# A change to a kernel

A Trainium2 kernel in Tile. Each change is traced through the code before it is run; then its result is given, and at the end why.

## The inputs

From the reference program:

~~~python
D_MODEL = 1024
BATCH = 1
SEQ = 256
DEPTH = 2
BRANCH_WIDTH = D_MODEL // 2
N_BRANCHES = 3
A_HEAD_DIM = 64
A_HEADS = BRANCH_WIDTH // A_HEAD_DIM
IDX_HEADS = 4
IDX_DIM = 64
INDEX_TOPK = 256
B_HEAD_DIM = 64
B_HEADS = BRANCH_WIDTH // B_HEAD_DIM
C_HEAD_DIM = 128
C_HEADS = BRANCH_WIDTH // C_HEAD_DIM
CONV_WIDTH = 4
DELTA_CHUNK = 64
Q_BLOCK = 128
ROPE_THETA = 500000.0
ROT_DIM = A_HEAD_DIM // 4
FFN_DIM = 2 * D_MODEL
NORM_EPS = 1e-6
L2_EPS = 1e-6
IN_SIZES = (
    A_HEADS * A_HEAD_DIM,
    A_HEAD_DIM,
    A_HEAD_DIM,
    IDX_HEADS * IDX_DIM,
    IDX_DIM,
    IDX_HEADS,
    3 * BRANCH_WIDTH,
    B_HEADS,
    3 * BRANCH_WIDTH,
    BRANCH_WIDTH,
    C_HEADS,
    C_HEADS,
    N_BRANCHES * D_MODEL,
)
IN_DIM = 7636
kernel_name = 'hybrid_dsa_fox_gdn_macaron'
_drawn_inputs = setup_inputs
def setup_inputs(seed: int = 0) -> dict:
    key = jax.random.key(seed)
    ks = jax.random.split(key, 24)
    f32 = jnp.float32
    def nrm(k, shape, scale):
        return jax.random.normal(k, shape, f32) * scale
    def gain(k, shape):
        return 1.0 + 0.02 * jax.random.normal(k, shape, f32)
    dt = jnp.exp(jax.random.uniform(ks[10], (DEPTH, C_HEADS), f32, np.log(0.001), np.log(0.1)))
    return {
        'x': nrm(ks[0], (BATCH, SEQ, D_MODEL), 1.0),
        'ffn1_norm': gain(ks[1], (DEPTH, D_MODEL)),
        'ffn1_w_in': nrm(ks[2], (DEPTH, D_MODEL, 2 * FFN_DIM), D_MODEL ** -0.5),
        'ffn1_w_out': nrm(ks[3], (DEPTH, FFN_DIM, D_MODEL), FFN_DIM ** -0.5),
        'mix_norm': gain(ks[4], (DEPTH, D_MODEL)),
        'w_in': nrm(ks[5], (DEPTH, D_MODEL, IN_DIM), D_MODEL ** -0.5),
        'b_gate': nrm(ks[6], (DEPTH, N_BRANCHES * D_MODEL), 0.1),
        'b_forget': 3.0 + nrm(ks[7], (DEPTH, B_HEADS), 0.5),
        'conv_w': nrm(ks[8], (DEPTH, CONV_WIDTH, 3 * BRANCH_WIDTH), CONV_WIDTH ** -0.5),
        'a_log': jnp.log(jax.random.uniform(ks[9], (DEPTH, C_HEADS), f32, 1.0, 16.0)),
        'dt_bias': dt + jnp.log(-jnp.expm1(-dt)),
        'delta_norm': gain(ks[11], (DEPTH, C_HEAD_DIM)),
        'w_branch_a': nrm(ks[12], (DEPTH, BRANCH_WIDTH, D_MODEL), BRANCH_WIDTH ** -0.5),
        'w_branch_b': nrm(ks[13], (DEPTH, BRANCH_WIDTH, D_MODEL), BRANCH_WIDTH ** -0.5),
        'w_branch_c': nrm(ks[14], (DEPTH, BRANCH_WIDTH, D_MODEL), BRANCH_WIDTH ** -0.5),
        'w_out': nrm(ks[15], (DEPTH, D_MODEL, D_MODEL), D_MODEL ** -0.5),
        'ffn2_norm': gain(ks[16], (DEPTH, D_MODEL)),
        'ffn2_w_in': nrm(ks[17], (DEPTH, D_MODEL, 2 * FFN_DIM), D_MODEL ** -0.5),
        'ffn2_w_out': nrm(ks[18], (DEPTH, FFN_DIM, D_MODEL), FFN_DIM ** -0.5),
        'final_norm': gain(ks[19], (D_MODEL,)),
    }
def setup_inputs(seed=0):
    import zlib
    import numpy as np
    out = dict(_drawn_inputs(seed))
    spreads = {}
    factors = {'ffn1_norm': 2.71, 'delta_norm': 5.07, 'ffn2_norm': 4.522, 'final_norm': 2.841}
    for name, (base, spread) in spreads.items():
        noise = np.random.default_rng([zlib.crc32(name.encode()), seed]).standard_normal(out[name].shape)
        drawn = base * np.exp(spread * noise) if base else spread * noise
        out[name] = jnp.asarray(drawn.astype(out[name].dtype))
    for name, factor in factors.items():
        out[name] = (out[name] * factor).astype(out[name].dtype)
    return out
~~~

## The kernel

This version passes the check below. Parts that the changes do not touch are left out, as marked.

~~~python
from contextlib import ExitStack
import numpy as np
import concourse.bass as bass
import concourse.tile as tile
from concourse import mybir
from concourse._compat import with_exitstack
F32 = mybir.dt.float32
F32R = mybir.dt.float32r
AF = mybir.ActivationFunctionType
OP = mybir.AluOpType
AX = mybir.AxisListType
P = 128
D = 1024
T = 256
KD = D // P
DEPTH = 2
FFN = 2 * D
BW = D // 2
CD = 128
EPS = 1e-6
L2_EPS = 1e-6
NEG = -1e30
GONE = -3e38
TOPK = T // 4
UK = 2
UN = 512
SCOLS = 468
S_IQ, S_IK, S_AK, S_AV, S_IW, S_BF, S_CB, S_CA = 0, 256, 320, 384, 448, 452, 460, 464
LEVELS = (16,)
C_ID, C_TRI, C_MASK, C_MASKT, C_LVL = 0, 128, 384, 640, 768
C_ROPE = C_LVL + 128 * len(LEVELS)
C_SEL = C_ROPE + 32
C_D16 = C_SEL + 10
C_O16 = C_D16 + 128
C_E16 = C_O16 + 128
N_CONST = C_E16 + 16
P_NORM, P_CONV = 0, 24
N_PAR = 72
R_DN, R_ALOG, R_DT, R_BF = 0, 128, 132, 136
N_ROW = 144
LOG1P = [1.0 / (2 * i + 1) for i in range(9)]
CP = 0.6
CADD = 1
SEQ = (("g", 0), ("g", 1), ("b", 0), ("g", 2), ("b", 1), ("b", 2))
PACE = 0.6
OFF = 1000
EOFF = 1000
GD = 3.0
LIM = 3.0
class Engine:
    def __init__(self, emit, engine, fixed, per):
        self.emit, self.engine, self.fixed, self.per, self.t = emit, engine, fixed, per, 0.0
    def __getattr__(self, name):
        f = getattr(self.engine, name)
        def call(*args, **kw):
            aps = [a for a in (*args, *kw.values()) if hasattr(a, "shape")]
            n = max(int(np.prod(a.shape[1:])) for a in aps)
# ... lines 58 to 68 left out
class Emit:
# ... lines 70 to 77 left out
        self.V = Engine(self, nc.vector, 0.07, 0.00104)
        self.S = Engine(self, nc.scalar, 0.1, 0.00083)
        self.G = Engine(self, nc.gpsimd, 0.1, 0.0022)
        self.tasks = []
        self.raw, self.parts = {}, {}
        self.dma_i = self.split_i = self.used = 0
    def issue_dma(self):
        i = self.dma_i
        if i < len(self.units):
            ap, n = self.units[i]
            r = self.raw_pool.tile([P, UK, UN], F32, name=f"raw{i}", tag="raw")
            self.nc.sync.dma_start(r[:, :, :n], ap)
            self.raw[i] = r
            self.dma_i += 1
    def split(self):
# ... lines 93 to 97 left out
        hi = self.hl_pool.tile([P, UK, UN], F32R, name=f"hi{i}", tag="hi")
        lo = self.hl_pool.tile([P, UK, UN], F32R, name=f"lo{i}", tag="lo")
        with self.tc.high_priority(offset=OFF):
            self.S.activation(hi[:, :, :n], r[:, :, :n], AF.Copy)
            self.V.tensor_tensor(lo[:, :, :n], r[:, :, :n], hi.bitcast(F32)[:, :, :n], op=OP.subtract)
        self.parts[i] = (hi, lo)
        self.split_i += 1
        self.issue_dma()
    def next_unit(self):
        while self.split_i < min(self.used + self.n_hl, len(self.units)):
            self.split()
        self.used += 1
        return self.parts.pop(self.used - 1)
    def mm(self, out, lhsT, rhs, start=True, stop=True, cost=0.218):
        self.nc.tensor.matmul(out, lhsT, rhs, start=start, stop=stop, skip_group_check=True)
        self.t += cost
    def tr(self, out, in_, ident):
        self.nc.tensor.transpose(out, in_, ident)
        self.t += 0.11
    def add(self, gen, rank=0, pace=PACE):
        task = [self.t, gen, self.t, rank, pace]
        self.tasks.append(task)
        self.tasks.sort(key=lambda a: a[3])
        return task
    def run(self, gen):
        task = self.add(gen)
        self.step(task)
        return task
    def step(self, task):
        self.fin, self.chain, self.last = self.t, self.t, None
        try:
            d = next(task[1]) or 0.0
            task[2] = max(task[2], self.fin + 0.25) + d
            task[0] = self.t + task[4] * max(task[2] - self.t, 0.0)
        except StopIteration:
            self.tasks = [a for a in self.tasks if a is not task]
    def live(self, task):
        return any(a is task for a in self.tasks)
    def tick(self):
        for task in list(self.tasks):
            if max(self.V.t, self.S.t) > self.t + self.limit:
                return
            if task[0] <= self.t and self.live(task):
                self.step(task)
    def finish(self, task):
        while self.live(task):
            self.step(task)
    def finish_all(self):
        while self.tasks:
            self.step(min(self.tasks, key=lambda a: a[0]))
@with_exitstack
def trunk_kernel(ctx: ExitStack, tc: tile.TileContext, x, consts, par, rows, bgate, fnorm,
# ... lines 150 to 153 left out
    cp = ctx.enter_context(tc.tile_pool(name="cp", bufs=1))
    rawp = ctx.enter_context(tc.tile_pool(name="rawp", bufs=4))
    hlp = ctx.enter_context(tc.tile_pool(name="hlp", bufs=3))
    wk = ctx.enter_context(tc.tile_pool(name="wk", bufs=2))
    dp = ctx.enter_context(tc.tile_pool(name="dp", bufs=2, space=bass.MemoryType.DRAM))
    ps = ctx.enter_context(tc.tile_pool(name="ps", bufs=4, space=bass.MemoryType.PSUM))
    pa = ctx.enter_context(tc.tile_pool(name="pa", bufs=2, space=bass.MemoryType.PSUM))
    pc = ctx.enter_context(tc.tile_pool(name="pc", bufs=2, space=bass.MemoryType.PSUM))
# ... lines 162 to 178 left out
    E = Emit(tc, rawp, hlp, units, 4, 3)
    V, S, G = E.V, E.S, E.G
    xs = cp.tile([P, 2, D], F32, name="xs")
    for tb in range(2):
        nc.sync.dma_start(xs[:, tb, :], x[tb])
    cst = cp.tile([P, N_CONST], F32, name="cst")
    nc.scalar.dma_start(cst, consts)
    prm = cp.tile([P, DEPTH, N_PAR], F32, name="prm")
    nc.scalar.dma_start(prm, par)
    for _ in range(4):
        E.issue_dma()
    row = cp.tile([P, DEPTH, N_ROW], F32, name="row")
    nc.scalar.dma_start(row, bass.AP(tensor=rows.tensor, offset=rows.offset,
                                     ap=[[0, P], [N_ROW, DEPTH], [1, N_ROW]]))
    ident = cst[:, C_ID:C_ID + P]
    tri1 = cst[:, C_TRI:C_TRI + 2 * P]
    ones = cst[:, C_TRI + P:C_TRI + 2 * P]
    mask = cst[:, C_MASK:C_MASK + 2 * P]
    maskT = cst[:, C_MASKT:C_MASKT + P]
    mhalf = cp.tile([P, 8], F32, name="mhalf")
    V.memset(mhalf, -0.5)
    phalf = cp.tile([P, 8], F32, name="phalf")
    V.memset(phalf, 0.5)
    has_m = any(p == "m" for p, _ in phases)
    if has_m:
        ohr = cp.tile([P, 8], F32R, name="ohr")
        V.tensor_copy(ohr, cst[:, C_SEL + 2:C_SEL + 10])
    def k4(name, dt=F32):
        return wk.tile([P, 1024], dt, name=name, tag="k4", bufs=21)
    def ktiles(name, n):
        return [v3(k4(name, F32R), 4) for _ in range(n)]
    def kt(s, k, n=1):
        return s[k // 4][:, k % 4, :] if n == 1 else s[k // 4][:, k % 4:k % 4 + n, :]
    def kt32(s, k, n=1):
        a = s[k // 4].bitcast(F32)
        return a[:, k % 4, :] if n == 1 else a[:, k % 4:k % 4 + n, :]
    def v3(t, a):
        return t.rearrange("p (a b) -> p a b", a=a)
    def sumsq(ssq, n):
        for tb in range(2):
            sq = wk.tile([P, 512], F32, name="sq", tag="k2", bufs=6)
            S.activation(sq, xs[:, tb, n * 512:(n + 1) * 512], AF.Square,
                                 accum_out=ssq[:, tb, n:n + 1])
    def rms(ssq):
        r = wk.tile([P, 2], F32, name="rstd", tag="rstd", bufs=2)
        V.tensor_tensor(r, ssq[:, :, 0], ssq[:, :, 1], op=OP.add)
        V.tensor_scalar(r, r, 1.0 / D, EPS, op0=OP.mult, op1=OP.add)
        G.tensor_tensor(out=r, in0=r, in1=mhalf[:, :2], op=OP.pow)
        return r
    def x_half(nrm, n, xh, xl, ssq):
        sumsq(ssq, n)
        yield
        for j in range(2):
            pt = (pa if j else pc).tile([P, 2, T], F32, name="xt", tag="s")
# ... lines 233 to 236 left out
            for i in range(2):
# ... lines 238 to 240 left out
                V.scalar_tensor_tensor(kt(xl, k), pt[:, i, :], gain, kt32(xh, k),
                                               op0=OP.mult, op1=OP.subtract)
    def new_xt():
        xh, xl = ktiles("xh", 2), ktiles("xl", 2)
        ssq = wk.tile([P, 2, 2], F32, name="ssq", tag="ssq", bufs=2)
        return xh, xl, ssq
    def form_a(pt, sh, sl, ks, wh, wl, n, first, last):
        for tb in range(2):
            t0 = tb * P
            for i in range(UK):
                k = ks + i
                a, b = first and i == 0, last and i == UK - 1
                E.mm(pt[tb][:, :n], kt(sh, k)[:, t0:t0 + P], wh[:, i, :n], a, False, 0.216)
                E.mm(pt[tb][:, :n], kt(sh, k)[:, t0:t0 + P], wl[:, i, :n], False, False, 0.216)
                E.mm(pt[tb][:, :n], kt(sl, k)[:, t0:t0 + P], wh[:, i, :n], False, b, 0.216)
                E.tick()
    def form_b(pt, sh, sl, ks, wh, wl, first, last):
        for m in range(4):
            o = pt[m // 2][:, (m % 2) * T:(m % 2 + 1) * T]
            m0 = m * P
            for i in range(UK):
                k = ks + i
                a, b = first and i == 0 and m % 2 == 0, last and i == UK - 1
                E.mm(o, wh[:, i, m0:m0 + P], kt(sh, k), a, False, 0.109)
                E.mm(o, wh[:, i, m0:m0 + P], kt(sl, k), False, False, 0.109)
                E.mm(o, wl[:, i, m0:m0 + P], kt(sh, k), False, b, 0.109)
            E.tick()
    def banks(name):
        return [ps.tile([P, 512], F32, name=name, tag="mm") for _ in range(2)]
    def gemm(sh, sl, form, n=UN, need=()):
        pt = banks("pt")
        for u in range(KD // UK):
            wh, wl = E.next_unit()
            for uu, task in need:
                if uu == u:
                    E.finish(task)
            if form == "a":
                form_a(pt, sh, sl, u * UK, wh, wl, n, u == 0, u == KD // UK - 1)
            else:
                form_b(pt, sh, sl, u * UK, wh, wl, u == 0, u == KD // UK - 1)
        return pt
    def ffn_act(pt, c, rs, hh, hl):
        h = []
        for tb in range(2):
            th = wk.tile([P, T], F32, name="th", tag="k1", bufs=5)
            S.activation(th, pt[tb][:, :T], AF.Tanh, scale=rs[:, 2 + tb:3 + tb])
            a = wk.tile([P, T], F32, name="ha", tag="k1", bufs=5)
            V.scalar_tensor_tensor(a, th, 1.0, pt[tb][:, :T], op0=OP.add, op1=OP.mult)
            b = wk.tile([P, T], F32, name="hb", tag="k1", bufs=5)
# ... lines 290 to 292 left out
        tp = (pa if c % 2 else pc).tile([P, 2, T], F32, name="hT", tag="s")
# ... lines 294 to 296 left out
        S.activation(kt(hh, 2 * c, 2), tp, AF.Copy)
        V.tensor_tensor(kt(hl, 2 * c, 2), tp, kt32(hh, 2 * c, 2), op=OP.subtract)
    def norm_gain(i, l):
        return prm[:, l, P_NORM + 8 * i:P_NORM + 8 * (i + 1)]
    def next_norm(pi):
        if pi + 1 < len(phases):
            p, l = phases[pi + 1]
            return norm_gain({"f1": 0, "m": 1, "f2": 2}[p], l)
        return None
    def ffn(pi, st):
# ... lines 307 to 311 left out
        for c in range(8):
            need = [(0, tasks[0]), (2, tasks[1])] if c == 0 else ()
            pt = gemm(xh, xl, "a", need=need)
            if c == 0:
                r = rms(ssq)
                rs = wk.tile([P, 6], F32, name="rs", tag="rs")
# ... lines 318 to 325 left out
                wh, wl = E.next_unit()
                E.finish(htask[u])
                form_a(pt, hh, hl, u * UK, wh, wl, UN, u == 0, u == 7)
            for tb in range(2):
                xn = xs[:, tb, n * 512:(n + 1) * 512]
                V.scalar_tensor_tensor(xn, pt[tb], 0.5, xn, op0=OP.mult, op1=OP.add)
            if nxt is not None:
                ntasks.append(E.run(x_half(nxt, n, new[0], new[1], new[2])))
            else:
                sumsq(new[2], n)
        return (*new, ntasks)
    def k2(name):
        return wk.tile([P, 512], F32, name=name, tag="k2", bufs=6)
    def tiny(name, n, bufs=2):
        return wk.tile([P, n], F32, name=name, tag="t_" + name, bufs=bufs)
    def rows_bc(r, name):
        pt = pa.tile([P, 512], F32, name="bc", tag="s")
        for tb in range(2):
            E.tr(pt[:, tb * P:(tb + 1) * P], r[:, tb:tb + 1].to_broadcast([P, P]), ident)
        o = wk.tile([P, T], F32, name=name, tag=name, bufs=1)
        S.activation(o, pt[:, :T], AF.Copy)
        return o
    def conv_evac(pt, xpad, rbc):
        for j in range(2):
            V.tensor_tensor(xpad[:, 2 * j:2 * j + 2, 3:], v3(pt[j], 2),
                                    rbc[:, None, :].to_broadcast([P, 2, T]), op=OP.mult)
    def conv(xpad, cw, blk, fm):
        f = v3(fm, 4)
        for m in range(4):
            w = lambda i: cw[:, 4 * (blk + m) + i:4 * (blk + m) + i + 1]
            S.activation(f[:, m, :], xpad[:, m, 0:T], AF.Copy, scale=w(0))
            for i in range(1, 4):
# ... lines 358 to 360 left out
        for j in range(2):
            s = slice(j * 512, (j + 1) * 512)
            th = k2("cth")
            S.activation(th, fm[:, s], AF.Tanh)
            V.scalar_tensor_tensor(fm[:, s], th, 1.0, fm[:, s], op0=OP.add, op1=OP.mult)
            yield
    def gates_small(l, sm, gd):
        rw = row[:, l]
        bc = lambda a, b: rw[:, None, a:b].to_broadcast([P, 2, b - a])
        z = tiny("z", 24)
        zv = v3(z, 2)
        V.tensor_tensor(zv[:, :, :8], sm[:, :, S_BF:S_BF + 8], bc(R_BF, R_BF + 8), op=OP.add)
        V.tensor_tensor(zv[:, :, 8:], sm[:, :, S_CA:S_CA + 4], bc(R_DT, R_DT + 4), op=OP.add)
        V.tensor_scalar(zv[:, :, :8], zv[:, :, :8], -1.0, None, op0=OP.mult)
        e = tiny("e", 24)
        V.scalar_tensor_tensor(e, z, -1.0, z, op0=OP.mult, op1=OP.max)
        S.activation(e, e, AF.Exp, scale=-1.0)
        bt = gd["beta"] = tiny("beta", 8)
        S.activation(v3(bt, 2), sm[:, :, S_CB:S_CB + 4], AF.Tanh, scale=0.5)
        ea = tiny("ea", 4)
        S.activation(ea, rw[:, R_ALOG:R_ALOG + 4], AF.Exp)
        V.tensor_scalar(bt, bt, 1.0, 0.5, op0=OP.add, op1=OP.mult)
        s = tiny("s", 24)
        V.tensor_scalar(s, e, 2.0, None, op0=OP.add)
        V.reciprocal(s, s)
        V.tensor_tensor(s, s, e, op=OP.mult)
        s2 = tiny("s2", 24)
        V.tensor_tensor(s2, s, s, op=OP.mult)
        p = tiny("p", 24)
        V.tensor_scalar(p, s2, LOG1P[-1], None, op0=OP.mult)
        for c in LOG1P[-2:0:-1]:
            V.scalar_tensor_tensor(p, p, c, s2, op0=OP.add, op1=OP.mult)
        V.scalar_tensor_tensor(p, p, 1.0, s, op0=OP.add, op1=OP.mult)
        V.tensor_scalar(z, z, 0.0, None, op0=OP.max)
        V.scalar_tensor_tensor(p, p, 2.0, z, op0=OP.mult, op1=OP.add)
        pv = v3(p, 2)
        lf = gd["lf"] = tiny("lf", 256, 1)
        V.tensor_scalar(lf.rearrange("p (t a h) -> p t a h", t=2, a=16),
                                pv[:, :, None, :8].to_broadcast([P, 2, 16, 8]), -1.0, None, op0=OP.mult)
        g = tiny("g", 8)
        V.scalar_tensor_tensor(v3(g, 2), pv[:, :, 8:], -1.0, ea[:, None, :].to_broadcast([P, 2, 4]),
                                       op0=OP.mult, op1=OP.mult)
        yield GD
        pt = pc.tile([P, 512], F32, name="gc", tag="s")
        E.mm(pt[:, 0:8], tri1[:, :P], g, True, True)
        E.mm(pt[:, 8:12], ones, g[:, 0:4], False, True)
        gc, ngc = gd["gc"], gd["ngc"] = tiny("gc", 12), tiny("ngc", 8)
        V.tensor_copy(gc, pt[:, 0:12])
        V.tensor_scalar(ngc, gc[:, :8], -1.0, None, op0=OP.mult)
        eg = gd["eg"] = tiny("eg", 12)
        S.activation(eg, gc, AF.Exp)
        kd = gd["kdec"] = tiny("kdec", 4)
        V.tensor_tensor(kd, gc[:, 8:12], gc[:, 0:4], op=OP.subtract)
        S.activation(kd, kd, AF.Exp)
    def branch_c(l, qkv, gd, hh, hl, need):
# ... lines 416 to 418 left out
        q4, kk4, vv4 = v3(fq, 4), v3(fk, 4), v3(fv, 4)
        ssk = tiny("ssk", 8)
        eT = []
        for t in range(2):
            pt = pc.tile([P, 512], F32, name="gr", tag="s")
            for h in range(4):
                E.tr(pt[:, h * P:(h + 1) * P], gd["gc"][:, 4 * t + h:4 * t + h + 1].to_broadcast([P, P]), ident)
            e = k2("eT")
            V.tensor_tensor(v3(e, 4), v3(pt, 4), maskT[:, None, :].to_broadcast([P, 4, P]), op=OP.add)
            for h in range(4):
                c = 4 * t + h
# ... lines 430 to 432 left out
            yield
        nT, wT = k4("nT"), k4("wT")
        sc = tiny("sc", 8)
        junk = tiny("junk", P)
        for t in range(2):
            for hp in range(2):
                pt = pc.tile([P, 2, 2, P], F32, name="gq", tag="s")
# ... lines 440 to 447 left out
                                                   accum_out=ssk[:, c:c + 1])
                c = 4 * t + 2 * hp
                s = sc[:, c:c + 2]
                V.tensor_scalar(ssk[:, c:c + 2], ssk[:, c:c + 2], L2_EPS, None, op0=OP.add)
                V.reciprocal(s, ssk[:, c:c + 2])
                V.tensor_tensor(s, s, gd["beta"][:, c:c + 2], op=OP.mult)
                for i in range(2):
                    ee = eT[t][:, (2 * hp + i) * P:(2 * hp + i + 1) * P]
                    for j, dst in ((0, nT), (1, wT)):
                        V.scalar_tensor_tensor(dst[:, (c + i) * P:(c + i + 1) * P], pt[:, i, j, :],
                                                       sc[:, c + i:c + i + 1], ee, op0=OP.mult, op1=OP.mult)
                yield
        rk = tiny("rk", 8)
        G.tensor_tensor(out=rk, in0=ssk, in1=phalf, op=OP.pow)
        kdf = tiny("kdf", 4)
        V.tensor_tensor(kdf, gd["kdec"], sc[:, :4], op=OP.mult)
        aq = tiny("aq", 8)
        for t in range(2):
            pt = pc.tile([P, 512], F32, name="qt", tag="s")
            for h in range(4):
                E.tr(pt[:, h * P:(h + 1) * P], q4[:, h, t * P:(t + 1) * P], ident)
            for h in range(4):
                c = 4 * t + h
                S.activation(junk, pt[:, h * P:(h + 1) * P], AF.Square, accum_out=aq[:, c:c + 1])
            yield
        V.tensor_scalar(aq, aq, L2_EPS, CD * EPS, op0=OP.add, op1=OP.mult)
        rv, kd = k4("rv"), k2("kd")
        for t in range(2):
            pt = pc.tile([P, 512], F32, name="vt", tag="s")
            for h in range(4):
                E.tr(pt[:, h * P:(h + 1) * P], vv4[:, h, t * P:(t + 1) * P], ident)
            for h in range(4):
                c = 4 * t + h
                S.activation(rv[:, c * P:(c + 1) * P], pt[:, h * P:(h + 1) * P], AF.Copy,
                                     scale=rk[:, c:c + 1])
            yield
        pt = pc.tile([P, 512], F32, name="kt", tag="s")
        for h in range(4):
            E.tr(pt[:, h * P:(h + 1) * P], kk4[:, h, 0:P], ident)
        for h in range(4):
            S.activation(kd[:, h * P:(h + 1) * P], pt[:, h * P:(h + 1) * P], AF.Copy, scale=kdf[:, h:h + 1])
        yield
        Z, X, T1 = k4("Z"), k4("X"), k4("T1")
        half = lambda a, t: a[:, t * 512:(t + 1) * 512]
        nd, nb, zc = k4("nd"), [k4("nb") for _ in range(2)], tiny("zc", P, 1)
        for t in range(2):
            V.tensor_tensor(v3(half(nd, t), 4), v3(half(nT, t), 4),
                            cst[:, None, C_O16:C_O16 + P].to_broadcast([P, 4, P]), op=OP.mult)
        cp16 = tiny("cp16", P, 1)
        V.tensor_reduce(v3(cp16, 8), nd.rearrange("p (q k r) -> p q r k", q=8, k=8), axis=AX.X, op=OP.add)
        G.tensor_copy(v3(zc, 8), cst[:, None, C_E16:C_E16 + 16].to_broadcast([P, 8, 16]))
        dr = dp.tile([P, P], F32, name="dr", tag="dr")
        nc.sync.dma_start(dr, cp16)
        for i in range(2):
            nc.sync.dma_start(nb[i], bass.AP(tensor=dr.tensor, offset=dr.offset + i * 1024,
                                               ap=[[2048, 8], [0, 16], [1, 1024]]))
        yield 4.0
        zv = v3(zc, 8)
        tmp = tiny("ztmp", P, 1)
        for m in range(15):
            k = 15 - m
            G.tensor_tensor(out=v3(tmp, 8)[:, :, :k], in0=nb[m // 8].rearrange("p (m q r) -> p m q r", m=8, q=8)[:, m % 8, :, m + 1:],
                            in1=zv[:, :, m:m + 1].to_broadcast([P, 8, k]), op=OP.mult)
            G.tensor_tensor(out=zv[:, :, m + 1:], in0=zv[:, :, m + 1:], in1=v3(tmp, 8)[:, :, :k], op=OP.subtract)
            if m % 4 == 3:
                yield
        for t in range(2):
            V.tensor_tensor(half(Z, t).rearrange("p (q k r) -> p q k r", q=4, k=8),
                            zv[:, 4 * t:4 * t + 4, None, :].to_broadcast([P, 4, 8, 16]),
                            cst[:, None, C_D16:C_D16 + P].rearrange("p o (k r) -> p o k r", k=8).to_broadcast([P, 4, 8, 16]),
                            op=OP.mult)
            V.transpose(half(X, t), half(Z, t))
        for t in range(2):
            pt = pc.tile([P, 512], F32, name="t1", tag="s")
            for h in range(4):
                c = 4 * t + h
                E.mm(pt[:, h * P:(h + 1) * P], nT[:, c * P:(c + 1) * P], X[:, c * P:(c + 1) * P])
            V.tensor_tensor(v3(half(T1, t), 4), v3(pt, 4),
                            cst[:, None, C_LVL:C_LVL + P].to_broadcast([P, 4, P]), op=OP.mult)
            yield
        for t in range(2):
            pt = pc.tile([P, 512], F32, name="dz", tag="s")
            for h in range(4):
                c = 4 * t + h
                E.mm(pt[:, h * P:(h + 1) * P], T1[:, c * P:(c + 1) * P], Z[:, c * P:(c + 1) * P])
            V.tensor_tensor(half(Z, t), half(Z, t), pt, op=OP.subtract)
            V.transpose(half(X, t), half(Z, t))
            yield
        nv, xv, zv8, tv = v3(nT, 8), v3(X, 8), v3(Z, 8), v3(T1, 8)
        for b in (32, 64):
            tops = range(0, P, 2 * b)
            for src in range(2):
                for r0 in tops:
                    top, bot = slice(r0, r0 + b), slice(r0 + b, r0 + 2 * b)
                    pt = pc.tile([P, 512], F32, name="lv", tag="s")
# ... lines 543 to 553 left out
            if b == 32:
                pt = pc.tile([P, 512], F32, name="xz", tag="s")
# ... lines 556 to 559 left out
                yield
        vh, o = T1, X
        St = k2("St")
        def solve(t):
            pt = pc.tile([P, 512], F32, name="vh", tag="s")
            for h in range(4):
                c = 4 * t + h
                E.mm(pt[:, h * P:(h + 1) * P], Z[:, c * P:(c + 1) * P], rv[:, c * P:(c + 1) * P])
            S.activation(half(vh, t), pt, AF.Copy)
        def wv(t):
            pt = pc.tile([P, 512], F32, name="wv", tag="s")
            for h in range(4):
                c = 4 * t + h
                E.mm(pt[:, h * P:(h + 1) * P], wT[:, c * P:(c + 1) * P], vh[:, c * P:(c + 1) * P])
            return pt
        solve(0)
        yield
        pt = pc.tile([P, 512], F32, name="st", tag="s")
# ... lines 578 to 580 left out
        pt = wv(0)
        V.tensor_copy(half(o, 0), pt)
        yield
        pt = pc.tile([P, 512], F32, name="ks", tag="s")
        for h in range(4):
            E.mm(pt[:, h * P:(h + 1) * P], kk4[:, h, P:T], St[:, h * P:(h + 1) * P])
        eks = k2("eks")
        for h in range(4):
            S.activation(eks[:, h * P:(h + 1) * P], pt[:, h * P:(h + 1) * P], AF.Copy,
                                 scale=gd["eg"][:, 4 + h:5 + h])
        V.tensor_tensor(half(rv, 1), half(rv, 1), eks, op=OP.subtract)
        pt = pc.tile([P, 512], F32, name="qs", tag="s")
        for h in range(4):
# ... lines 594 to 600 left out
        pt = wv(1)
        V.tensor_tensor(half(o, 1), half(o, 1), pt, op=OP.add)
        so = tiny("so", 8)
        for c in range(8):
            S.activation(junk, o[:, c * P:(c + 1) * P], AF.Square, accum_out=so[:, c:c + 1])
        V.scalar_tensor_tensor(so, so, 1.0 / CD, aq, op0=OP.mult, op1=OP.add)
        G.tensor_tensor(out=so, in0=so, in1=mhalf, op=OP.pow)
# ... lines 608 to 612 left out
        for j in range(2):
            pt = pc.tile([P, 2, T], F32, name="yc", tag="s")
# ... lines 615 to 620 left out
            S.activation(kt(hh, 8 + 2 * j, 2), pt, AF.Copy)
            V.tensor_tensor(kt(hl, 8 + 2 * j, 2), pt, kt32(hh, 8 + 2 * j, 2), op=OP.subtract)
    def rope(t, n0, nh):
        for tb in range(2):
            v = t[:, tb, n0:n0 + 64 * nh].rearrange("p (h d) -> p h d", d=64)
            x1, x2 = v[:, :, 0:8], v[:, :, 8:16]
            c = cst[:, None, C_ROPE + 8 * tb:C_ROPE + 8 * tb + 8].to_broadcast([P, nh, 8])
            s = cst[:, None, C_ROPE + 16 + 8 * tb:C_ROPE + 24 + 8 * tb].to_broadcast([P, nh, 8])
            r = [tiny(f"rp{i}", 64).rearrange("p (h d) -> p h d", d=8)[:, :nh, :] for i in range(4)]
            for o, a, b in ((r[0], x1, c), (r[1], x2, s), (r[2], x2, c), (r[3], x1, s)):
                G.tensor_tensor(out=o, in0=a, in1=b, op=OP.mult)
            G.tensor_tensor(out=x1, in0=r[0], in1=r[1], op=OP.subtract)
            G.tensor_tensor(out=x2, in0=r[2], in1=r[3], op=OP.add)
    def softmax_pv(br, bias, score, pv, hh, hl):
# ... lines 635 to 637 left out
        def logits(j):
            b, p0, npair = jobs[j]
            n = P * (b + 1)
            L = k4("L")
            lv = L.rearrange("p (h s) -> p h s", s=n)
            nh = 2 * npair
            mx, rs = tiny("mx", 8, 3), tiny("rsum", 8, 3)
            pts = [pa.tile([P, npair, n], F32, name="lg", tag="s") for _ in range(2)]
            for i in range(npair):
                for g in range(2):
                    score(pts[g][:, i, :], rows[g], p0 + i, g, b, i == 0)
            for g in range(2):
                V.tensor_tensor(lv[:, g * npair:(g + 1) * npair, :], pts[g],
                                bias(b)[:, None, :].to_broadcast([P, npair, n]), op=OP.add)
            V.tensor_reduce(mx[:, :nh], lv, axis=AX.X, op=OP.max, negate=True)
            for h in range(nh):
# ... lines 654 to 659 left out
        def transposes(j):
            b, p0, npair = jobs[j]
            lv = pr.pop(j)
            ptt[j] = []
            for kb in range(b + 1):
                for h0 in range(0, 2 * npair, 4):
                    pt = pa.tile([P, 512], F32, name="pT", tag="s")
                    for h in range(4):
                        E.tr(pt[:, h * P:(h + 1) * P], lv[:, h0 + h, kb * P:(kb + 1) * P], ident)
                    o = k2("PT")
                    S.activation(o, pt, AF.Copy)
                    ptt[j].append(o)
        def values(j):
            b, p0, npair = jobs[j]
            pts = ptt.pop(j)
            pt = pa.tile([P, npair, P], F32, name="pv", tag="s")
# ... lines 676 to 697 left out
    def branch_a(sm, aq, hh, hl):
# ... lines 699 to 709 left out
        for tb in range(2):
            pt = pa.tile([P, 4, P], F32, name="ti", tag="s")
# ... lines 712 to 719 left out
        for b in range(2):
            n = P * (b + 1)
            r = k4("rel")
            for g in range(2):
                pt = pa.tile([P, 2, T], F32, name="ix", tag="s")
# ... lines 725 to 728 left out
            sc = wk.tile([P, T], F32, name="score", tag="k1", bufs=5)
# ... lines 730 to 743 left out
            bb = wk.tile([P, T], F32, name="selb", tag=f"selb{b}", bufs=1)
# ... lines 745 to 747 left out
            if b == 0:
                for tb in range(2):
                    pt = pa.tile([P, 4, P], F32, name="tq", tag="s")
# ... lines 751 to 753 left out
        def score(o, rr, p, g, b, first):
            E.mm(o, qv[rr, p, b * P:(b + 1) * P], iv[rr, 3, :P * (b + 1)], first, True, cost=0.217 * (b + 1))
        def pv(pt, rows, pe, po, p0, npair, kb, first, last):
            for rr, m in zip(rows, (pe, po)):
                E.mm(pt[rr].rearrange("p a b -> p (a b)"), sm[:, kb, S_AV:S_AV + 64], m, first, last,
                     cost=0.12 * npair)
        yield from softmax_pv(0, lambda b: bias[b][:, :P * (b + 1)], score, pv, hh, hl)
    def branch_b(gd, bq, bk, bv, hh, hl, after):
        E.finish(after)
        pt = pa.tile([P, 512], F32, name="cc", tag="s")
# ... lines 764 to 766 left out
        cr = wk.tile([P, T], F32R, name="cr", tag="cr", bufs=1)
        cq = wk.tile([P, T], F32R, name="cq", tag="cq", bufs=1)
        ct = wk.tile([P, T], F32, name="ct", tag="ct", bufs=1)
        V.tensor_copy(cq, pt[:, 0:T])
        V.tensor_scalar(ct, cq.bitcast(F32), cst[:, C_SEL:C_SEL + 1], None, op0=OP.mult)
        V.scalar_tensor_tensor(cr, pt[:, 0:T], cst[:, C_SEL + 1:C_SEL + 2], ct,
                                       op0=OP.mult, op1=OP.subtract)
        yield
        qv, kv, vv = v3(bq, 4), v3(bk, 4), v3(bv, 2)
        def score(o, rr, p, g, b, first):
            n = P * (b + 1)
            h = 2 * p + g
            E.mm(o, qv[rr, p, b * P:(b + 1) * P], kv[rr, p, :n], first, False, cost=0.217 * (b + 1))
            E.mm(o, ohr[rr, h:h + 1].to_broadcast([64, P]), cr[rr, :n], False, True, cost=0.109)
        def pv(pt, rows, pe, po, p0, npair, kb, first, last):
            for i in range(npair):
                for g, m in enumerate((pe, po)):
                    h = 2 * (p0 + i) + g
                    E.mm(pt[rows[g], i, :], vv[:, kb, 64 * h:64 * h + 64], m[:, i * P:(i + 1) * P],
                         first and i == 0, last, cost=0.135)
        yield from softmax_pv(1, lambda b: mask[:, P * (1 - b):], score, pv, hh, hl)
    def mixer(pi, st):
        xh, xl, ssq, tasks = st
# ... lines 790 to 792 left out
        cw = wk.tile([P, 48], F32, name="cw", tag="cw", bufs=1)
        S.mul(cw, prm[:, l, P_CONV:P_CONV + 48], 0.5)
        xpads = wk.tile([P, 2, 4, T + 3], F32, name="xpads", tag="mrg", bufs=1)
# ... lines 796 to 798 left out
        for c in range(3):
            pt = gemm(xh, xl, "b", need=[(0, tasks[0]), (2, tasks[1])] if c == 0 else ())
            if c == 0:
                r = rms(ssq)
                r8 = tiny("r8", 2)
                V.tensor_scalar(r8, r, 0.125, None, op0=OP.mult)
                rbc = rows_bc(r, "rbc")
                rbc8 = wk.tile([P, T], F32, name="rbc8", tag="rbc8", bufs=1)
                G.tensor_scalar(rbc8, rbc, 0.125, None, op0=OP.mult)
            xpad = xpads[:, c % 2]
            with tc.high_priority(offset=EOFF):
                conv_evac(pt, xpad, rbc)
                fm = k4("fm" + "qkv"[c])
            need.append(E.run(conv(xpad, cw, 4 * c, fm)))
            qkv.append(fm)
        pt = gemm(xh, xl, "a", n=SCOLS)
        sm = wk.tile([P, 2, SCOLS], F32, name="sm", tag="sm", bufs=1)
        with tc.high_priority(offset=EOFF):
            for tb in range(2):
                S.activation(sm[:, tb, :], pt[tb][:, :SCOLS], AF.Copy, scale=r[:, tb:tb + 1])
        need.append(E.run(gates_small(l, sm, gd)))
        if CADD == 0:
            tcc = E.add(branch_c(l, qkv, gd, hh, hl, need), -1, CP)
        pt = gemm(xh, xl, "a")
        aq = k4("aq")
        with tc.high_priority(offset=EOFF):
            for tb in range(2):
                S.activation(v3(aq, 2)[:, tb, :], pt[tb], AF.Copy, scale=r8[:, tb:tb + 1])
        if CADD == 1:
            tcc = E.add(branch_c(l, qkv, gd, hh, hl, need), -1, CP)
        ta = E.run(branch_a(sm, v3(aq, 2), hh, hl))
        if CADD == 2:
            tcc = E.add(branch_c(l, qkv, gd, hh, hl, need), -1, CP)
        pt = gemm(xh, xl, "a")
        zs = gd["zs"] = k4("zs")
        with tc.high_priority(offset=EOFF):
            for tb in range(2):
                z = zs[:, tb * 512:(tb + 1) * 512]
                S.activation(z, pt[tb], AF.Copy, scale=r[:, tb:tb + 1])
                th = k2("zth")
                S.activation(th, z, AF.Tanh, scale=0.5)
                V.scalar_tensor_tensor(z, th, 1.0, z, op0=OP.add, op1=OP.mult)
                dn = row[:, l, None, R_DN:R_DN + P].to_broadcast([P, 4, P])
                V.scalar_tensor_tensor(v3(z, 4), v3(z, 4), 0.5, dn, op0=OP.mult, op1=OP.mult)
        if CADD == 3:
            tcc = E.add(branch_c(l, qkv, gd, hh, hl, need), -1, CP)
        bqk = []
        for i in range(2):
            pt = gemm(xh, xl, "b")
            o = k4("bqk")
            with tc.high_priority(offset=EOFF):
                for j in range(2):
                    V.tensor_tensor(v3(o[:, j * 512:(j + 1) * 512], 2), v3(pt[j], 2),
                                            (rbc8, rbc)[i][:, None, :].to_broadcast([P, 2, T]), op=OP.mult)
            bqk.append(o)
        pt = gemm(xh, xl, "a")
        bv = k4("bv")
        with tc.high_priority(offset=EOFF):
            for tb in range(2):
                S.activation(v3(bv, 2)[:, tb, :], pt[tb], AF.Copy, scale=r[:, tb:tb + 1])
        tbb = E.add(branch_b(gd, bqk[0], bqk[1], bv, hh, hl, ta))
        m = wk.tile([P, 2, D], F32, name="mrg", tag="mrg", bufs=1)
        mt = []
        mh, ml = [None] * 2, [None] * 2
        def m_half(n):
            yield
            mh[n], ml[n] = ktiles("mh", 1)[0], ktiles("ml", 1)[0]
            for j in range(2):
                pt = (pa if j else pc).tile([P, 2, T], F32, name="mt", tag="s")
                for i in range(2):
                    k = 4 * n + 2 * j + i
                    for tb in range(2):
                        E.tr(pt[:, i, tb * P:(tb + 1) * P], m[:, tb, k * P:(k + 1) * P], ident)
                k = 4 * n + 2 * j
                S.activation(kt(mh, k, 2), pt, AF.Copy, scale=0.5)
                V.scalar_tensor_tensor(kt(ml, k, 2), pt, 0.5, kt32(mh, k, 2), op0=OP.mult, op1=OP.subtract)
        gates = [[], [], []]
        def gate(br):
            for n in range(2):
                bg = k2("bg")
                nc.sync.dma_start(bg, bass.AP(tensor=bgate.tensor,
                                                offset=bgate.offset + l * 3 * D + br * D + n * 512,
                                                ap=[[0, P], [1, 512]]))
                pt = gemm(xh, xl, "a")
                tt = wk.tile([P, 2, 512], F32, name="gate", tag="gate", bufs=4)
                with tc.high_priority(offset=EOFF):
                    for tb in range(2):
                        V.scalar_tensor_tensor(tt[:, tb, :], pt[tb], r[:, tb:tb + 1], bg, op0=OP.mult, op1=OP.add)
                        S.activation(tt[:, tb, :], tt[:, tb, :], AF.Tanh, scale=0.5)
                gates[br].append(tt)
        def branch(br):
            ts = gates[br]
            E.finish((ta, tbb, tcc)[br])
            for n in range(2):
                pt = banks("pbr")
                for u in range(2):
                    wh, wl = E.next_unit()
                    form_a(pt, hh, hl, 4 * br + UK * u, wh, wl, UN, u == 0, u == 1)
                with tc.high_priority(offset=EOFF):
                    for tb in range(2):
                        mm = m[:, tb, n * 512:(n + 1) * 512]
                        if br == 0:
                            V.scalar_tensor_tensor(mm, ts[n][:, tb, :], 1.0, pt[tb], op0=OP.add, op1=OP.mult)
                        else:
                            tmp = k2("mtmp")
                            V.scalar_tensor_tensor(tmp, ts[n][:, tb, :], 1.0, pt[tb], op0=OP.add, op1=OP.mult)
                            V.tensor_tensor(mm, mm, tmp, op=OP.add)
                if br == 2:
                    mt.append(E.run(m_half(n)))
        for kind, br in SEQ:
            (gate if kind == "g" else branch)(br)
        new = new_xt()
        po = [banks("pmo") for _ in range(2)]
# ... lines 912 to 921 left out
                    if n == 0:
                        ntasks = [E.run(x_half(nxt, 0, *new)) if nxt is not None else sumsq(new[2], 0)]
        ntasks.append(E.run(x_half(nxt, 1, *new)) if nxt is not None else sumsq(new[2], 1))
        return (*new, ntasks)
    first = new_xt()
    g0 = norm_gain({"f1": 0, "m": 1, "f2": 2}[phases[0][0]], phases[0][1])
    st = (*first, [E.run(x_half(g0, n, *first)) for n in range(2)])
    for pi, (p, l) in enumerate(phases):
        st = ffn(pi, st) if p != "m" else mixer(pi, st)
    E.finish_all()
    r = rms(st[2])
    for n in range(2):
        gf = wk.tile([P, 512], F32, name="gf", tag="k2", bufs=6)
        nc.sync.dma_start(gf, bass.AP(tensor=fnorm.tensor, offset=fnorm.offset + n * 512, ap=[[0, P], [1, 512]]))
        for tb in range(2):
            o = wk.tile([P, 512], F32, name="of", tag="k2", bufs=6)
            V.scalar_tensor_tensor(o, xs[:, tb, n * 512:(n + 1) * 512], r[:, tb:tb + 1], gf,
                                           op0=OP.mult, op1=OP.mult)
            (nc.sync if tb else nc.scalar).dma_start(out[tb, :, n * 512:(n + 1) * 512], o)
def pack(w, n=UN):
    lead = w.shape[:-2]
    k, c = w.shape[-2:]
    w = w.reshape(*lead, k // (UK * P), UK, P, c // n, n)
    a = len(lead)
    return np.ascontiguousarray(w.transpose(*range(a), a + 3, a, a + 2, a + 1, a + 4))
def pack_ffn_in(w):
    l, k, c = w.shape
    w = w.reshape(l, k, 2, 8, c // 16).transpose(0, 1, 3, 2, 4).reshape(l, k, c)
    return pack(w)
def shape_consts():
# ... lines 952 to 962 left out
    c[:, C_D16:C_D16 + P] = i[:, None] // 16 == i[None, :] // 16
    c[:, C_O16:C_O16 + P] = c[:, C_D16:C_D16 + P] - np.eye(P)
    c[:, C_E16:C_E16 + 16] = i[:, None] % 16 == i[None, :16]
    pos = np.arange(T, dtype=np.float32)
    inv = np.power(np.float32(500000.0), -np.arange(0, 16, 2, dtype=np.float32) / np.float32(16))
# ... lines 968 to 978 left out
def layout(inp):
# ... lines 980 to 983 left out
    par[:, :, P_CONV:] = a["conv_w"].reshape(DEPTH, 4, 12, P).transpose(3, 0, 2, 1).reshape(P, DEPTH, 48)
    rows = np.concatenate([a["delta_norm"], a["a_log"], a["dt_bias"], a["b_forget"]], axis=1)
    w = a["w_in"]
    o = np.cumsum([0, 512, 64, 64, 256, 64, 4, 1536, 8, 1536, 512, 4, 4, 3072])
    col = lambda i: w[:, :, o[i]:o[i + 1]]
    wms = pack(np.concatenate([col(3), col(4), col(1), col(2), col(5), col(7), col(10), col(11)], axis=2), SCOLS)[:, 0]
    wmx = pack(np.concatenate([col(8), col(0), col(6), col(9), col(12)], axis=2))
    wbr = np.stack([pack(a["w_branch_" + n]) for n in "abc"], axis=1)
    return {
        "x": a["x"].reshape(2, P, D), "consts": shape_consts(), "par": par, "rows": rows,
# ... lines 994 to 998 left out
def kernel(**inputs):
# ... lines 1000 to 1003 left out
    for name, v in layout(inputs).items():
        v = np.ascontiguousarray(v)
        arrays[f"in_{name}"] = v
        args[name] = nc.dram_tensor(f"in_{name}", v.shape, mybir.dt.from_np(v.dtype), kind="ExternalInput").ap()
    out = nc.dram_tensor("out_0", (2, P, D), F32, kind="ExternalOutput").ap()
# ... lines 1009 to 1013 left out
~~~

## The check

Each version is built for the chip and then run in the instruction-level simulator with its race detector on. The run must end, and the outputs must be finite and agree with the reference within bounds. A version can fail by a data race, a semaphore race, a deadlock, NaN or inf, wrong values, a read of memory that it has not written, or a refusal by the build. The simulator fills memory that was never written with NaN and refuses most reads of bytes that still belong to an earlier tile. Tile gives a tile its slot at its first write; tiles of one tag take their slots in the order in which the code first writes them, while other ready work may be reordered; a deadlock over slots is found when the kernel is built.

## Change 1, to the kernel above

~~~diff
--- before.py
+++ after.py
@@ -39,10 +39,13 @@
 R_DN, R_ALOG, R_DT, R_BF = 0, 128, 132, 136
 N_ROW = 144
 LOG1P = [1.0 / (2 * i + 1) for i in range(9)]
-CP = 0.6
-CADD = 1
+CP = 0.5
+K2 = 6
+K4 = 21
+GB = 4
+CADD = 3
 SEQ = (("g", 0), ("g", 1), ("b", 0), ("g", 2), ("b", 1), ("b", 2))
-PACE = 0.6
+PACE = 0.9
 OFF = 1000
 EOFF = 1000
 GD = 3.0
@@ -204,7 +207,7 @@
         ohr = cp.tile([P, 8], F32R, name="ohr")
         V.tensor_copy(ohr, cst[:, C_SEL + 2:C_SEL + 10])
     def k4(name, dt=F32):
-        return wk.tile([P, 1024], dt, name=name, tag="k4", bufs=21)
+        return wk.tile([P, 1024], dt, name=name, tag="k4", bufs=K4)
     def ktiles(name, n):
         return [v3(k4(name, F32R), 4) for _ in range(n)]
     def kt(s, k, n=1):
@@ -216,7 +219,7 @@
         return t.rearrange("p (a b) -> p a b", a=a)
     def sumsq(ssq, n):
         for tb in range(2):
-            sq = wk.tile([P, 512], F32, name="sq", tag="k2", bufs=6)
+            sq = wk.tile([P, 512], F32, name="sq", tag="k2", bufs=K2)
             S.activation(sq, xs[:, tb, n * 512:(n + 1) * 512], AF.Square,
                                  accum_out=ssq[:, tb, n:n + 1])
     def rms(ssq):
@@ -335,7 +338,7 @@
                 sumsq(new[2], n)
         return (*new, ntasks)
     def k2(name):
-        return wk.tile([P, 512], F32, name=name, tag="k2", bufs=6)
+        return wk.tile([P, 512], F32, name=name, tag="k2", bufs=K2)
     def tiny(name, n, bufs=2):
         return wk.tile([P, n], F32, name=name, tag="t_" + name, bufs=bufs)
     def rows_bc(r, name):
@@ -457,6 +460,20 @@
                         V.scalar_tensor_tensor(dst[:, (c + i) * P:(c + i + 1) * P], pt[:, i, j, :],
                                                        sc[:, c + i:c + i + 1], ee, op0=OP.mult, op1=OP.mult)
                 yield
+        half = lambda a, t: a[:, t * 512:(t + 1) * 512]
+        nd, nb, zc = k4("nd"), [k4("nb") for _ in range(2)], tiny("zc", P, 1)
+        for t in range(2):
+            V.tensor_tensor(v3(half(nd, t), 4), v3(half(nT, t), 4),
+                            cst[:, None, C_O16:C_O16 + P].to_broadcast([P, 4, P]), op=OP.mult)
+        cp16 = tiny("cp16", P, 1)
+        V.tensor_reduce(v3(cp16, 8), nd.rearrange("p (q k r) -> p q r k", q=8, k=8), axis=AX.X, op=OP.add)
+        V.tensor_copy(v3(zc, 8), cst[:, None, C_E16:C_E16 + 16].to_broadcast([P, 8, 16]))
+        dr = dp.tile([P, P], F32, name="dr", tag="dr")
+        nc.sync.dma_start(dr, cp16)
+        for i in range(2):
+            nc.sync.dma_start(nb[i], bass.AP(tensor=dr.tensor, offset=dr.offset + i * 1024,
+                                               ap=[[2048, 8], [0, 16], [1, 1024]]))
+        yield
         rk = tiny("rk", 8)
         G.tensor_tensor(out=rk, in0=ssk, in1=phalf, op=OP.pow)
         kdf = tiny("kdf", 4)
@@ -487,30 +504,16 @@
         for h in range(4):
             S.activation(kd[:, h * P:(h + 1) * P], pt[:, h * P:(h + 1) * P], AF.Copy, scale=kdf[:, h:h + 1])
         yield
-        Z, X, T1 = k4("Z"), k4("X"), k4("T1")
-        half = lambda a, t: a[:, t * 512:(t + 1) * 512]
-        nd, nb, zc = k4("nd"), [k4("nb") for _ in range(2)], tiny("zc", P, 1)
-        for t in range(2):
-            V.tensor_tensor(v3(half(nd, t), 4), v3(half(nT, t), 4),
-                            cst[:, None, C_O16:C_O16 + P].to_broadcast([P, 4, P]), op=OP.mult)
-        cp16 = tiny("cp16", P, 1)
-        V.tensor_reduce(v3(cp16, 8), nd.rearrange("p (q k r) -> p q r k", q=8, k=8), axis=AX.X, op=OP.add)
-        G.tensor_copy(v3(zc, 8), cst[:, None, C_E16:C_E16 + 16].to_broadcast([P, 8, 16]))
-        dr = dp.tile([P, P], F32, name="dr", tag="dr")
-        nc.sync.dma_start(dr, cp16)
-        for i in range(2):
-            nc.sync.dma_start(nb[i], bass.AP(tensor=dr.tensor, offset=dr.offset + i * 1024,
-                                               ap=[[2048, 8], [0, 16], [1, 1024]]))
-        yield 4.0
         zv = v3(zc, 8)
         tmp = tiny("ztmp", P, 1)
         for m in range(15):
             k = 15 - m
-            G.tensor_tensor(out=v3(tmp, 8)[:, :, :k], in0=nb[m // 8].rearrange("p (m q r) -> p m q r", m=8, q=8)[:, m % 8, :, m + 1:],
+            V.tensor_tensor(out=v3(tmp, 8)[:, :, :k], in0=nb[m // 8].rearrange("p (m q r) -> p m q r", m=8, q=8)[:, m % 8, :, m + 1:],
                             in1=zv[:, :, m:m + 1].to_broadcast([P, 8, k]), op=OP.mult)
-            G.tensor_tensor(out=zv[:, :, m + 1:], in0=zv[:, :, m + 1:], in1=v3(tmp, 8)[:, :, :k], op=OP.subtract)
+            V.tensor_tensor(out=zv[:, :, m + 1:], in0=zv[:, :, m + 1:], in1=v3(tmp, 8)[:, :, :k], op=OP.subtract)
             if m % 4 == 3:
                 yield
+        Z, X, T1 = k4("Z"), k4("X"), k4("T1")
         for t in range(2):
             V.tensor_tensor(half(Z, t).rearrange("p (q k r) -> p q k r", q=4, k=8),
                             zv[:, 4 * t:4 * t + 4, None, :].to_broadcast([P, 4, 8, 16]),
@@ -875,12 +878,12 @@
         gates = [[], [], []]
         def gate(br):
             for n in range(2):
-                bg = k2("bg")
+                bg = wk.tile([P, 512], F32, name="bg", tag="bg", bufs=2)
                 nc.sync.dma_start(bg, bass.AP(tensor=bgate.tensor,
                                                 offset=bgate.offset + l * 3 * D + br * D + n * 512,
                                                 ap=[[0, P], [1, 512]]))
                 pt = gemm(xh, xl, "a")
-                tt = wk.tile([P, 2, 512], F32, name="gate", tag="gate", bufs=4)
+                tt = wk.tile([P, 2, 512], F32, name="gate", tag="gate", bufs=GB)
                 with tc.high_priority(offset=EOFF):
                     for tb in range(2):
                         V.scalar_tensor_tensor(tt[:, tb, :], pt[tb], r[:, tb:tb + 1], bg, op0=OP.mult, op1=OP.add)
@@ -931,10 +934,10 @@
     E.finish_all()
     r = rms(st[2])
     for n in range(2):
-        gf = wk.tile([P, 512], F32, name="gf", tag="k2", bufs=6)
+        gf = wk.tile([P, 512], F32, name="gf", tag="k2", bufs=K2)
         nc.sync.dma_start(gf, bass.AP(tensor=fnorm.tensor, offset=fnorm.offset + n * 512, ap=[[0, P], [1, 512]]))
         for tb in range(2):
-            o = wk.tile([P, 512], F32, name="of", tag="k2", bufs=6)
+            o = wk.tile([P, 512], F32, name="of", tag="k2", bufs=K2)
             V.scalar_tensor_tensor(o, xs[:, tb, n * 512:(n + 1) * 512], r[:, tb:tb + 1], gf,
                                            op0=OP.mult, op1=OP.mult)
             (nc.sync if tb else nc.scalar).dma_start(out[tb, :, n * 512:(n + 1) * 512], o)
~~~

### Trace

1. The diff in order.
- Constants: `CP` 0.6 to 0.5, `CADD` 1 to 3, `PACE` 0.6 to 0.9; new `K2 = 6`, `K4 = 21`, `GB = 4`.
- `k4`, `sumsq`, `k2`, `gf`, `of` and the `gate` tile take these names as `bufs`; the values are unchanged.
- `branch_c`: `half`, `nd`, `nb`, `zc`, `cp16`, the `dr` store and the two loads move up, to behind the `gq` loop. Their `yield 4.0` becomes `yield`, and the `zc` copy moves from `G` to `V`.
- `branch_c`: `Z, X, T1 = ...` moves below the 15-step substitution, whose two operations per step move from `G` to `V`.
- `gate`: `bg` leaves tag `k2` for a new tag `bg`, 2 buffers of 2048 bytes.

2. Names. `half` is defined before `half(nd, t)`; `zv` is still built before the loop. `Z`, `X`, `T1` are first used by `half(Z, t)` after the loop. `rk`, `kdf`, `aq`, `rv`, `kd` read none of the moved names. Every moved name is bound before use.

3. Who writes the moved bytes? `nT` is filled by the `gq` loop: t=0,1, hp=0,1, c=0,2,4,6, with i adding 1, so all eight 128-column blocks exist before `nd` reads it. `nd` is written in two halves of 512, and `cp16` is reduced from all 1024: output [P,8,16], input [P,8,16,8], reducing k. `zc` is written over all 128 columns. `dr` is written whole from `cp16`, then `nb[i]` is read from offset i*1024 with pattern [2048,8],[0,16],[1,1024]. The last index is 1024+7*2048+1023 = 16383, the end of 128*128. No unwritten byte.

4. Do the `nb` loads wait for the `dr` store? The Trainium skill's DMA page says two DMAs through one engine are not ordered and a completion wait is needed. Both accesses name tile `dr` (`dr.tensor`), so the dependency is the one between a write and a read of one tile, for which the framework emits the wait. The `yield 4.0` carried no wait: `step` only adds d to `task[2]`. Changing it moves issue times only.

5. The substitution on `V`. m=0: `tmp[:, :, :15]` = `nb[0]` slice m+1.. (15) times `zv` column 0 broadcast; then `zv[:, :, 1:]` loses it. m=7 has k=8 and uses `nb[0]` row 7; m=8 uses `nb[1]` row 0; m=14 has k=1 and `nb[1]` row 6. Index lengths agree. The in-place subtract has output equal to in0 exactly, fp32 `tensor_tensor`, which has no 2-port mode by the VectorE page, so no half-split overlap. Both SBUF inputs start at partition 0. All operands are SBUF fp32, legal for `V`. Same-engine read-after-write on `tmp` and `zv` gets a semaphore from the framework. Closed.

6. `V` queue order: could `V` block on `nb` while something that feeds `nb` sits behind it on `V`? The feeders are `nd`, the reduce and the `dr` DMA, all issued several yields earlier. No cycle there.

7. Tag `k2`, 6 slots. In `branch_c`: two `eT` live from the `gr` loop to the end of `gq`, then `kd`, `St`, `eks`. Attention `PT`: a job with b=1, npair 2 makes two, and b=0, npair 4 makes two. `bg` was one more live across a whole gemm; it is gone. `K2` is still 6, so demand falls at each such point. The later start of c can put `eT` beside branch a's `PT`: 2+4 = 6 even with two jobs in hand, if the transient `zth` and `cth` are over in their own step. How `values` and `transposes` interleave is left out.

8. New tag `bg`: in each trip one tile is loaded, gemm runs, two `scalar_tensor_tensor` read it. Two slots rotate with the last read always in the same trip. Closed.

9. Tag `k4`, 21 slots. Does moving `nd`/`nb` raise the peak? Old at `nb`: `fq fk nT wT rv nb nb` = 7 (`fv` dead after `vt`, `nd` dead after the reduce, Z/X/T1 not yet written). New at `nb`: `fq fk fv nT wT nb nb` = 7. New at `vt`: `nd` dead, `rv` in: 8. After the substitution `nb` die, then `fq fk nT wT rv Z X T1` = 8, as before. The peak of c is unchanged; it is held a little longer.

10. With the other tasks: xh/xl 4, `zs` 1, `bqk` 2, `bv` 1, c 8 = 16. After branch 0 releases its part, branch b adds two `hh`/`hl` tiles and about two `L`: 20. Before branch 0 is consumed, hh/hl of a make two more, 22, if b already writes its result while two `L` remain. Does the change push toward that? `PACE` 0.9 slows b, while c starts one gemm later (about 10 us) with pace 0.5. Slower b moves its first result toward or past branch 0; c reaches 8 later. The old schedule faced the same sum. `softmax_pv` and the `lv` lines are left out, so this stays an open possibility, not a found cycle.

11. Does slower pacing break issue order? `xpads[:, c % 2]` at c=2 overwrites c=0's pad; no printed `finish` separates them, so `conv` 0 must have issued its four m reads. Two gemms of form b lie between: 4*4*2*3*0.109 = 10.5 us each, 21 us with 32 ticks. Each m issues about 0.3 us on `S` and about 1 us on `V`; even 0.9 of a 2 us chain per step over six steps is about 11 us, and task order favours conv 0. `V` also carries 4 splits of about 1.1 us per gemm, which fits. A margin remains, though part of `conv` is left out.

12. `CADD` 3: `gd["zs"]` is set before `tcc` exists; `gd["lf"]` is set in the first step of `gates_small`, which `E.run` takes at once. `tcc` is bound before `branch` uses it. `branch_c` receives `need`, filled by then with conv and gate tasks. Closed.

13. Space: `bg` adds 4096. Printed large items: constants 14856, raw 16384, hi/lo 24576, k4 86016, k2 12288, k1 5120, mrg 8288, rbc pair 2048, sm 3744, cw 192, gate 16384, bg 4096, selb 2048, cr/cq/ct 3072, lf/junk/zc/cp16/ztmp 3584, rp 2048: 204744. Small tiles add roughly 2 KiB, giving near 207000 against about 208 KiB. Tiles in left-out lines cannot be counted; the printed sum fits.

14. Weighing: no printed line gives a wrong byte, an illegal operand or a missing wait. The riskiest new access is the `V` read of `nb` after its early load, closed by the tracked chain `cp16`, `dr`, `nb`. What remains is slot pressure on `k4` under the new pacing and, less, SBUF space. The forecast is a pass, with a slot deadlock the leading alternative.

Verdict before the run: it passes the check (chance of passing: 73 in 100).

### Result

The version passed the check.

## Why change 1 passed

A near version deadlocked:

~~~text
DeadlockException: Deadlock detected!
Tile bg_3580 (needed by I-3581, InstDMACopy from kernel.py::882) is waiting for a slot of tag 'bg' (without tag= or offset=, a tile's tag is its name) of pool 'wk' (bufs=2); all of that tag's slots are held by bg_3302, bg_3419.
Tile gate_3414 (needed by I-3415, InstTensorScalarPtr from kernel.py::70) is waiting for a slot of tag 'gate' (without tag= or offset=, a tile's tag is its name) of pool 'wk' (bufs=2); all of that tag's slots are held by gate_3164, gate_3297.
[cut]
~~~

From that version to this one:

~~~diff
--- before.py
+++ after.py
@@ -40,11 +40,11 @@
 N_ROW = 144
 LOG1P = [1.0 / (2 * i + 1) for i in range(9)]
-CP = 0.3
+CP = 0.5
 K2 = 6
 K4 = 21
-GB = 2
+GB = 4
 CADD = 3
 SEQ = (("g", 0), ("g", 1), ("b", 0), ("g", 2), ("b", 1), ("b", 2))
-PACE = 1.2
+PACE = 0.9
 OFF = 1000
 EOFF = 1000
@@ -468,5 +468,5 @@
         cp16 = tiny("cp16", P, 1)
         V.tensor_reduce(v3(cp16, 8), nd.rearrange("p (q k r) -> p q r k", q=8, k=8), axis=AX.X, op=OP.add)
-        G.tensor_copy(v3(zc, 8), cst[:, None, C_E16:C_E16 + 16].to_broadcast([P, 8, 16]))
+        V.tensor_copy(v3(zc, 8), cst[:, None, C_E16:C_E16 + 16].to_broadcast([P, 8, 16]))
         dr = dp.tile([P, P], F32, name="dr", tag="dr")
         nc.sync.dma_start(dr, cp16)
@@ -509,7 +509,7 @@
         for m in range(15):
             k = 15 - m
-            G.tensor_tensor(out=v3(tmp, 8)[:, :, :k], in0=nb[m // 8].rearrange("p (m q r) -> p m q r", m=8, q=8)[:, m % 8, :, m + 1:],
+            V.tensor_tensor(out=v3(tmp, 8)[:, :, :k], in0=nb[m // 8].rearrange("p (m q r) -> p m q r", m=8, q=8)[:, m % 8, :, m + 1:],
                             in1=zv[:, :, m:m + 1].to_broadcast([P, 8, k]), op=OP.mult)
-            G.tensor_tensor(out=zv[:, :, m + 1:], in0=zv[:, :, m + 1:], in1=v3(tmp, 8)[:, :, :k], op=OP.subtract)
+            V.tensor_tensor(out=zv[:, :, m + 1:], in0=zv[:, :, m + 1:], in1=v3(tmp, 8)[:, :, :k], op=OP.subtract)
             if m % 4 == 3:
                 yield
~~~

The place that could break is the life of the `gate` tiles. `SEQ` starts `("g", 0), ("g", 1), ("b", 0)`, and each `gate(br)` writes two tiles that `branch(br)` reads only later, so four are live before the first release. `GB = 4` on `bufs=GB` holds exactly four. `branch(0)` then frees two, which `gate(2)` takes, and the peak stays four.

The near version has `GB = 2`. Its message shows `gate_3414` waiting while `gate_3164` and `gate_3297` hold both slots: likely the first tile of `gate(1)` behind the pair of `gate(0)`. Only `branch(0)` frees that pair. But `ps` has `bufs=4`: the two `pt` pairs of `gate(1)` fill tag `mm`, and their reader is the instruction that must write the gate tile. So `banks("pbr")` gets no bank, and the cycle closes. The bank part comes from the code; the printed message is cut.

`bg_3302` and `bg_3419` are likely held by the same stalled readers, with `bg_3580` queued behind them, a consequence. The deciding rule comes from code and message: a tag with fewer slots than tiles written before the first release deadlocks when that release needs something the blocked writers hold, here the four `mm` banks. The build found it, so nothing reached a chip.

The trace in hindsight. The outcome was right, but the decisive count is missing. Step 1 records that `GB = 4` leaves the value unchanged, and no later step counts `gate` tiles over `SEQ`. Step 8 closes `bg` by its last read in the same trip; that holds only while the gate write in that trip can get a slot. The sum 204744 and the 10.5 us gemm recompute.

Steps 7 and 10 rested on the left-out parts of `softmax_pv`, and step 11 on those of `conv` plus guessed times. The result settles their doubts for this build and simulator run: `k4` and `k2` slots did not deadlock, space sufficed, and `xpads` gave no wrong values. A chip was not run.

To carry over. When a change turns a tile's `bufs` into a constant, count the tiles written before the first release in the fixed order (here four for `g0`, `g1` before `b0`), and check whether that release needs PSUM banks held by the blocked writers.
